# A change to a kernel

A Trainium2 kernel in raw Bass. Each change is traced through the code before it is run; then its result is given, and at the end why.

## The inputs

From the reference program:

~~~python
D_MODEL = 1024
BATCH = 1
SEQ = 256
DEPTH = 2
N_A_LAYERS = DEPTH // 2
N_B_LAYERS = DEPTH - N_A_LAYERS
N_DENSE_LAYERS = (DEPTH + 1) // 2
N_MOE_LAYERS = DEPTH // 2
MLA_HEADS = 8
MLA_NOPE = 64
MLA_ROPE = 32
MLA_V = 64
MLA_QK = MLA_NOPE + MLA_ROPE
MLA_Q_LORA = 384
MLA_KV_LORA = 256
ROPE_BASE = 10000.0
SB_HEADS = 16
SB_KV_HEADS = 4
SB_GROUP = SB_HEADS // SB_KV_HEADS
SB_HEAD_DIM = 64
D_FF = 2816
N_EXPERTS = 8
TOP_K = 2
D_FF_EXPERT = 2816
PLE_DIM = 256
Q_BLOCK = 128
EPS = 1e-6
kernel_name = "yoco_mla_stickbreaking_moe_ple"
~~~

The reference program's inputs, by name, type and shape:

~~~text
x: float32 [1, 256, 1024]
p: float32 [2, 1, 256, 256]
positions: int32 [1, 256]
norm_attn_a: float32 [1, 1024]
w_a_in: float32 [1, 1024, 672]
norm_q_lat: float32 [1, 384]
norm_kv_lat: float32 [1, 256]
w_q_up: float32 [1, 384, 768]
w_kv_up: float32 [1, 256, 1024]
qk_norm_q: float32 [1, 96]
qk_norm_k: float32 [1, 96]
w_a_out: float32 [1, 512, 1024]
norm_kv_shared: float32 [1024]
w_kv_shared: float32 [1024, 512]
norm_attn_b: float32 [1, 1024]
w_q_b: float32 [1, 1024, 1024]
w_o_b: float32 [1, 1024, 1024]
norm_ffn: float32 [2, 1024]
w_ffn_gu: float32 [1, 1024, 5632]
w_ffn_down: float32 [1, 2816, 1024]
w_router: float32 [1, 1024, 8]
w_exp_gu: float32 [1, 8, 1024, 5632]
w_exp_down: float32 [1, 8, 2816, 1024]
norm_ple: float32 [2, 1024]
w_ple_gate: float32 [2, 1024, 1024]
w_ple_up: float32 [2, 256, 1024]
~~~

## The kernel

This version passes the check below. Parts that the changes do not touch are left out, as marked.

~~~python
from contextlib import ExitStack
import math
import numpy as np
import concourse.bass as bass
from concourse import mybir
F32 = mybir.dt.float32
F32R = mybir.dt.float32r
I32 = mybir.dt.int32
ALU = mybir.AluOpType
ACT = mybir.ActivationFunctionType
AX = mybir.AxisListType
P = 128
D = 1024
T = 256
NT = T // P
KD = D // P
# ... lines 17 to 19 left out
QK = NOPE + ROPE
# ... lines 21 to 23 left out
HB, G, HD = 16, 4, 64
FF = 2816
GW = 256
NG = FF // GW
NF = FF // P
E = 8
SLOTS = 96
TILES = (3, 3, 3, 2, 3, 3, 3, 2)
TURN_RANK = (0, 1, 2, 6, 3, 4, 5, 7)
PINNED = 1024.0
GROUPS = ((0, 8), (8, 8), (16, 6))
EUNITS = 35
# ... lines 36 to 39 left out
G_ATTN_A, G_FFN, G_PLE, G_KVS, G_ATTN_B, G_LAT = 0, 8, 24, 40, 48, 56
NGAIN = G_LAT + NLAT
def ring_plan():
# ... lines 43 to 56 left out
    tail = [("ple_up1", 0)] + [("ple_gate1", u) for u in range(4)]
    return order, tail, front
def expert_plan():
    def gu(g):
        return [("gu", g, k) for k in range(KD)]
    def down(g):
        return [("down", g, u) for u in range(GROUPS[g][1] // 2)]
    lead = gu(0) + gu(1)
    rest = down(0) + gu(2) + down(1)
    body = rest + gu(0) + down(2) + gu(1)
    alone = rest + down(2)
    place = {("lead", "gu", 0, k): (2048 * (k + 1)) % (8 * 2048) for k in range(KD)}
    place.update({("lead", "gu", 1, k): 1024 * 17 + 2048 * k for k in range(KD)})
    for kind in ("body", "alone"):
        place.update({(kind, "down", 0, u): 1024 * 16 + 2048 * u for u in range(4)})
        place.update({(kind, "gu", 2, k): 1024 * 24 + 1536 * k if k < 6 else 1536 * (k - 6) for k in range(KD)})
        place.update({(kind, "down", 1, u): 1024 * 3 + 2048 * u for u in range(4)})
        place.update({(kind, "down", 2, u): 1024 * 27 + 2048 * u for u in range(3)})
# ... lines 75 to 79 left out
    free["alone"] = [9, 10, 11, 12, *gu2_first, 2, 3, 4, 5, 24, 25, 26]
    free["body"] = [1, 2, 3, 4, 5, 5, 6, 7, 8, 8, 9, 10, *range(11, 15), *range(15, 23), 24, 25, 26, *range(28, 36)]
    free["end"] = [*free["body"][:16], 24, 25, 26]
    return lead, body, alone, place, free
def build(nc, a, out):
    order, tail, FRONT = ring_plan()
    LEAD, BODY, ALONE, home, place_free = expert_plan()
    DENSE_UNITS = 3 * NG
    place = {k: i for i, k in enumerate(order)}
    unit_no = {k: (i + 1) % 8 if i < 8 else i for i, k in enumerate(LEAD + ALONE)}
    es = ExitStack()
    def sb(name, shape, dt=F32, stack=None):
        return (stack or es).enter_context(nc.sbuf_tensor(name, shape, dt))
    def sem(name):
        return es.enter_context(nc.semaphore(name))
    ps = es.enter_context(nc.psum_tensor("ps", [P, 8, 512], F32))
    h = sb("h", [P, NT, D])
    hs = sb("hs", [P, NT, D])
    hnT = sb("hnT", [P, KD, T])
    junk = sb("junk", [P, D])
    ident = sb("ident", [P, P])
    lower = sb("lower", [P, P])
    before = sb("before", [P, P])
    ones = sb("ones", [P, P])
    slot_no = sb("slot_no", [P, 3, 2 * P])
# ... lines 105 to 110 stand in the diff
    wr = sb("wr", [P, KD, E])
    ffn_gain = sb("ffn_gain", [P, D])
    sumsq = sb("sumsq", [P, 6, NT])
    rstd = sb("rstd", [P, 6, NT])
    mean_sq = sb("mean_sq", [P, 9 * NT, HA])
    newton = sb("newton", [P, HA])
    before_experts = ExitStack()
    ring = sb("ring", [P, NSLOT, SLOT], F32, before_experts)
    ph = ExitStack()
# ... lines 120 to 124 left out
    pos_i = sb("pos_i", [P, NT], I32, ph)
# ... lines 126 to 134 left out
    latT = sb("latT", [P, NLAT, T], F32, ph)
# ... lines 136 to 143 left out
    qkT = sb("qkT", [QK, 2, HA, T], F32, ph)
# ... lines 145 to 149 left out
    numbers = ExitStack()
    slot_no_i = sb("slot_no_i", [P, 3, 2 * P], I32, numbers)
# ... lines 152 to 162 left out
    d_silu = sb("d_silu", [P, 2, T], F32, dense_parts)
    d_h = sb("d_h", [P, 2, T], F32, dense_parts)
    d_high = sb("d_high", [P, 2, T], F32R, dense_parts)
    d_low = sb("d_low", [P, 2, T], F32R, dense_parts)
    dense_parts.close()
    ph.close()
    ph = ExitStack()
    hnT2 = sb("hnT2", [P, KD, T], F32, ph)
    negT = sb("negT", [P, P], F32, ph)
    qTB = sb("qTB", [P, KD, T], F32, ph)
    kTB = sb("kTB", [P, G, T], F32, ph)
    vB = sb("vB", [P, NT, G * HD], F32, ph)
    gates = ExitStack()
    sig0 = sb("sig0", [P, NT, D], F32, gates)
    gates.close()
    zm = sb("zm", [P, 3, 1536], F32, ph)
    sp = sb("sp", [P, 3, 1536], F32, ph)
    oTB = sb("oTB", [P, KD, T], F32, ph)
    ph.close()
    before_experts.close()
    moe = ExitStack()
    wring = sb("wring", [P, 33 * 1024], F32, moe)
    route = ExitStack()
    lg = sb("lg", [P, NT, E], F32, route)
    cmp_gt = sb("cmp_gt", [P, NT, E, E], F32, route)
    cmp_eq = sb("cmp_eq", [P, NT, E, E], F32, route)
    rank = sb("rank", [P, NT, E], F32, route)
    top = sb("top", [P, NT], F32, route)
    ntop = sb("ntop", [P, NT], F32, route)
    picked = sb("picked", [P, NT, E], F32, route)
    gexp = sb("gexp", [P, NT, E], F32, route)
    gsum = sb("gsum", [P, NT], F32, route)
    gate = sb("gate", [P, NT, E], F32, route)
    slot_of = sb("slot_of", [P, NT, E], F32, route)
    load = sb("load", [P, E], F32, route)
    load_rank = sb("load_rank", [P, E], F32, route)
    hot = sb("hot", [P, E, E], F32, route)
    hot_of = sb("hot_of", [P, NT, E, E], F32, route)
    turn_load = sb("turn_load", [P, E], F32, route)
    turn_no = sb("turn_no", [P, E], F32, route)
# ... lines 203 to 210 stand in the diff
    e_silu = sb("e_silu", [P, 6, P], F32, route)
    e_h = sb("e_h", [P, 6, P], F32, route)
    ehT = sb("ehT", [P, 6, P], F32, route)
    ye_high = sb("ye_high", [P, 2, 512], F32R, route)
    ye_low = sb("ye_low", [P, 2, 512], F32R, route)
# ... lines 216 to 223 stand in the diff
    pool_chain, dve_chain, act_chain = map(sem, ("pool_chain", "dve_chain", "act_chain"))
    ident_ready, consts_ready, masks_b_ready = map(sem, ("ident_ready", "consts_ready", "masks_b_ready"))
    gains_T, gains_read, p_T, pT_done = map(sem, ("gains_T", "gains_read", "p_T", "pT_done"))
    sq_done, mean_ready, seed_ready, hs_done, hT_done, hnT_done, h_updated = map(
        sem, ("sq_done", "mean_ready", "seed_ready", "hs_done", "hT_done", "hnT_done", "h_updated"))
    angles_done, trig_done = map(sem, ("angles_done", "trig_done"))
    a_ready, lat_sq_done, lat_scaled, lat_T, latT_done = map(
        sem, ("a_ready", "lat_sq_done", "lat_scaled", "lat_T", "latT_done"))
    q_done, kv_done, kpe_copied, tab_done, q_squared, k_squared, squares_read, qk_ready = map(
        sem, ("q_done", "kv_done", "kpe_copied", "tab_done", "q_squared", "k_squared", "squares_read", "qk_ready"))
    qk_T, qT_done, kT_done, kT_high_done = map(sem, ("qk_T", "qT_done", "kT_done", "kT_high_done"))
    sc_ready, sc_read, exp_done, probs_ready, probs_T, probsT_done, oA_ready, oTA_done, a_out_ready, o_b_ready = map(
        sem, ("sc_ready", "sc_read", "exp_done", "probs_ready", "probs_T", "probsT_done", "oA_ready", "oTA_done", "a_out_ready", "o_b_ready"))
    high_done, low_done = map(sem, ("high_done", "low_done"))
    hn_ready, hn_high_done, hn_low_done = map(sem, ("hn_ready", "hn_high_done", "hn_low_done"))
    d_gu_half, d_gu_first, d_gu, d_silu_done, d_act_done, d_high_done, d_low_done, d_down, d_sum_ready = map(
        sem, ("d_gu_half", "d_gu_first", "d_gu", "d_silu_done", "d_act_done", "d_high_done", "d_low_done", "d_down", "d_sum_ready"))
    gate_ready, up_ready, sig_done = map(sem, ("gate_ready", "up_ready", "sig_done"))
    k_ready, v_ready, qB_ready, kTB_done, vB_done, qTB_done = map(sem, ("k_ready", "v_ready", "qB_ready", "kTB_done", "vB_done", "qTB_done"))
    z_ready, zm_done, ln_done, sp_done, sum_ready, w_done, att_done, oB_ready, oTB_done = map(
        sem, ("z_ready", "zm_done", "ln_done", "sp_done", "sum_ready", "w_done", "att_done", "oB_ready", "oTB_done"))
    lg_ready, top_found, top_done, gexp_done, picked_done, pos_ready, route_done, order_done = map(
        sem, ("lg_ready", "top_found", "top_done", "gexp_done", "picked_done", "pos_ready", "route_done", "order_done"))
    e_pick, e_pickT, e_pickT_done, e_xg, e_xg_done, e_used, e_silu_done, e_act_done = map(
# ... lines 248 to 253 stand in the diff
    def view(pos, k, n):
        return slot_of_unit(pos)[:, 0:k * n].rearrange("p (k n) -> p k n", k=k)
    def rows(w, k0, k1):
        return w.rearrange("(k p) n -> p k n", p=P)[:, k0:k1, :]
    def gu_rows(w, u):
        g, k0 = u // 2, (u % 2) * 4
        return w.rearrange("(k p) (s n) -> p k s n", p=P, s=2)[:, k0:k0 + 4, :, g * GW:(g + 1) * GW]
# ... lines 261 to 267 left out
    def arrivals(units, slot, first=0):
        return sum(16 * (2 if name in TWO_LOADS else 1) for i, (name, _) in enumerate(units) if (first + i) % NSLOT == slot)
    def landed_wait(eng, pos):
        slot = pos % NSLOT
        eng.wait_ge(landed[slot], arrivals(order[:pos + 1], slot))
    def expert_landed(eng, i, n):
        front = arrivals(order, i) if i < NSLOT else 0
        eng.wait_ge(landed[i], front + 16 * (n + 1) if isinstance(n, int) else n * 16 + (front + 16))
    def unit_at(kind, name, g, i):
        start = home[kind, name, g, i]
        n = 1024 if name == "down" else P * GROUPS[g][1]
        return wring[:, start:start + 2 * n].rearrange("p (s n) -> p s n", s=2)
    def expert_dma(sp_, kind, name, g, i, e):
        f0 = GROUPS[g][0]
        if name == "gu":
            w = a["w_exp_gu"][0, bass.ds(e, 1)].rearrange("e k n -> (e k) n").rearrange("(k p) (s n) -> p k s n", p=P, s=2)
            src = w[:, i, :, f0 * P:(f0 + GROUPS[g][1]) * P]
        else:
            w = a["w_exp_down"][0, bass.ds(e, 1)].rearrange("e k n -> (e k) n")
            src = rows(w, f0 + 2 * i, f0 + 2 * i + 2)
        sp_.dma_start(unit_at(kind, name, g, i), src).then_inc(landed[unit_no[name, g, i]], 16)
    def used_count(kind, name, g):
        last_ = {"lead": LEAD, "body": BODY, "alone": ALONE}[kind]
        at = max(j for j, u in enumerate(last_) if u[:2] == (name, g)) + 1
# ... lines 292 to 297 stand in the diff
            "kv_up": (a["w_kv_up"][0], 2, HA * (NOPE + VD), 2), "a_out": (a["w_a_out"][0], 2, D, 4),
            "ffn_down": (a["w_ffn_down"][0], 2, D, NF), "ple_gate0": (a["w_ple_gate"][0], 2, D, KD),
            "ple_up0": (a["w_ple_up"][0], 2, D, 2), "kv_shared": (a["w_kv_shared"], 4, 2 * G * HD, KD),
            "q_b": (a["w_q_b"][0], 2, D, KD), "o_b": (a["w_o_b"][0], 2, D, KD),
        }
        if name == "ffn_gu":
            dst, src = view(pos, 4, 2 * GW), gu_rows(a["w_ffn_gu"][0], u)
            for s in range(2):
                sp_.dma_start(dst[:, :, s * GW:(s + 1) * GW], src[:, :, s, :]).then_inc(landed[pos % NSLOT], 16)
# ... lines 307 to 309 left out
        dst, src = view(pos, k1 - k0, n), rows(w, k0, k1)
        sp_.dma_start(dst, src).then_inc(landed[pos % NSLOT], 16)
    def released(name, u):
        return {
            "a_in": (a_ready, NT), "q_up": (q_done, NT), "kv_up": (kv_done, NT), "a_out": (a_out_ready, NT),
            "ffn_gu": (d_gu if u % 2 else d_gu_half, u // 2 + 1), "ffn_down": (d_down, u + 1), "ple_gate0": (gate_ready, NT),
# ... lines 316 to 328 left out
    def r_norm(k, t):
        return NT * k + t + (3 * NT if k else 0)
    @block.sync
    def _(sp_):
        for t in range(NT):
            sp_.dma_start(h[:, t, :], a["x"][0, t * P:(t + 1) * P, :]).then_inc(x_in[t], 16)
        for i, (w, n, r0) in enumerate((
            ("norm_attn_a", 8, G_ATTN_A), ("norm_ffn", 16, G_FFN), ("norm_ple", 16, G_PLE), ("norm_attn_b", 8, G_ATTN_B),
# ... lines 337 to 343 left out
        for w, gain in enumerate((a["qk_norm_q"], a["qk_norm_k"])):
# ... lines 345 to 348 left out
        sp_.dma_start(ffn_gain[:, :], a["norm_ffn"][1:2, :].to_broadcast([P, D])).then_inc(ffn_gain_in, 16)
# ... lines 350 to 354 left out
        def loads(kind, units, n, e_of, free):
            for i, (name, g, u) in enumerate(units):
                c = place_free[free][i]
                if isinstance(n, int):
                    if EUNITS * n + c:
                        sp_.wait_ge(e_used, EUNITS * n + c)
                else:
                    sp_.wait_ge(e_used, n * EUNITS + c)
                expert_dma(sp_, kind, name, g, u, e_of(i))
        for k, (name, g, u) in enumerate(LEAD):
# ... lines 365 to 367 left out
                sp_.wait_ge(o_b_ready, NT)
            expert_dma(sp_, "lead", name, g, u, 0)
        e = 0
        for n in range(E - 1):
            if n == 0:
                sp_.wait_ge(order_done, 1)
            after = sp_.value_load(expert_at[0:1, n + 1:n + 2], min_val=0, max_val=E - 1)
# ... lines 375 to 384 stand in the diff
                    for base in (1, 2):
                        n = sp_.snap(passes)
                        e = sp_.value_load(expert_at[0:1, bass.ds(i, 1)], min_val=0, max_val=E - 1)
# ... lines 388 to 398 stand in the diff
                sp_.wait_ge(h_updated, 8 + 2 * t + half + 1)
                sp_.dma_start(out[0, t * P:(t + 1) * P, cols], h[:, t, cols]).then_inc(out_sem, 16)
        sp_.wait_ge(out_sem, 16 * 2 * NT)
    @block.gpsimd
    def _(pool):
        chain = [0]
        def link(ins):
            chain[0] += 1
            ins.then_inc(pool_chain, 1)
            pool.wait_ge(pool_chain, chain[0])
        link(pool.memset(ident[:], 0.0))
        pool.affine_select(out=ident[:], in_=ident[:], compare_op=ALU.not_equal, fill=1.0, base=0,
                           pattern=[[-1, P]], channel_multiplier=1).then_inc(ident_ready, 1)
        link(pool.memset(ones[:], 1.0))
        link(pool.affine_select(out=lower[:], in_=ones[:], compare_op=ALU.is_ge, fill=0.0, base=0,
                                pattern=[[-1, P]], channel_multiplier=1))
# ... lines 415 to 428 left out
        for i in range(E):
            link(pool.memset(turn_rank[:, i:i + 1], float(TURN_RANK[i])))
            if i == 0 or TILES[i] < 3:
                link(pool.memset(turn_cap[:, i:i + 1], 32.0 * TILES[i] + (0.0 if i else PINNED)))
# ... lines 433 to 440 left out
    def _(act):
        chain = [0]
        def link(ins):
            chain[0] += 1
            ins.then_inc(act_chain, 1)
            act.wait_ge(act_chain, chain[0])
        def load_ln_exp():
            act.preload_act_table_set("natural_log_exp_and_others")
        def rsqrt_seed(r, dst):
            act.wait_ge(mean_ready, r + 1)
            link(act.activation(dst, mean_sq[:, r, 0:dst.shape[1]], ACT.Ln))
            act.activation(dst, dst, ACT.Exp, scale=-0.5).then_inc(seed_ready, 1)
        def norm_tile(k, t):
# ... lines 454 to 457 left out
            if NT * k + t:
                act.wait_ge(sq_done, NT * k + t)
            act.activation(junk[:], h[:, t, :], ACT.Square, accum_out=sumsq[:, k, t:t + 1]).then_inc(sq_done, 1)
            rsqrt_seed(r_norm(k, t), rstd[:, k, t:t + 1])
        def norm(k):
            for t in range(NT):
                norm_tile(k, t)
# ... lines 465 to 478 left out
        for i in range(2):
            act.wait_ge(p_T, i + 1)
            act.copy(pT[:, i].rearrange("p c t -> p (c t)"), ps[:, 6 + i, :]).then_inc(pT_done, 1)
# ... lines 482 to 504 left out
        for t in range(NT):
            act.wait_ge(qk_T, NT + t + 1)
            act.mul(qkT[:, 1, 4:8, t * P:(t + 1) * P], ps[0:QK, 5 + 2 * t, :].rearrange("p (h n) -> p h n", h=4), nope_gain[:, 1:2]).then_inc(kT_high_done, 1)
        def highs(dst, i):
            for c in range(4):
                act.wait_ge(hn_ready, 4 * i + c + 1)
                t, half = c // 2, c % 2
                act.copy(dst[:, 4 * half:4 * half + 4, t * P:(t + 1) * P], hnT[:, 4 * half:4 * half + 4, t * P:(t + 1) * P]).then_inc(hn_high_done, 1)
        scale = 1.0 / math.sqrt(QK)
        def probs_copy(j):
# ... lines 515 to 518 left out
            act.copy(probsT[:, j % 2], ps[:, b:b + 2, 0:3 * P]).then_inc(probsT_done, 1)
# ... lines 520 to 527 left out
        def outputs_copy(b):
            act.wait_ge(oA_ready, 2 * b + 2)
            act.copy(oTA[:, 2 * b:2 * b + 2, :].rearrange("p c t -> p (c t)"), ps[:, 4 + b, :]).then_inc(oTA_done, 1)
        def high(i):
# ... lines 532 to 535 left out
            act.copy(w_high[:, i % NSPLIT, :], slot_of_unit(pos)).then_inc(high_done, 1)
# ... lines 537 to 552 left out
        for g in range(NG):
            if g:
                high(3 * g + 2)
            for f in range(2):
# ... lines 557 to 559 left out
                act.activation(d_silu[:, f, :], ps[:, 4 + 2 * f, 0:T], ACT.Silu).then_inc(d_silu_done, 1)
            if g < NG - 1:
                high(3 * g + 3)
            for f in range(2):
# ... lines 564 to 566 left out
                act.copy(d_high[:, f, :], d_h[:, f, :]).then_inc(d_high_done, 1)
# ... lines 568 to 572 left out
        for t in range(NT):
            act.wait_ge(gate_ready, t + 1)
            act.activation(sig0[:, t, :], banks(4 + 2 * t, 6 + 2 * t), ACT.Sigmoid).then_inc(sig_done, 1)
# ... lines 576 to 580 left out
        act.copy(vB[:].rearrange("p t d -> p (t d)"), ps[:, 1, :]).then_inc(vB_done, 1)
        def queries_copy(b):
            act.wait_ge(qB_ready, b + 1)
            act.mul(qTB[:, 2 * b:2 * b + 2, :].rearrange("p c t -> p (c t)"), ps[:, 4 + b, :], HD ** -0.5).then_inc(qTB_done, 1)
# ... lines 585 to 605 left out
        norm(4)
# ... lines 607 to 609 left out
        def used(kind, name, g, n):
            c = used_count(kind, name, g)
            act.wait_ge(e_used, EUNITS * n + c if isinstance(n, int) else n * EUNITS + c)
# ... lines 613 to 622 left out
        def turned_low(g, n, nb):
            act.wait_ge(e_T, n * 3 + (g + 1))
            act.copy(ehT[:, 0:nb, :].rearrange("p i n -> p (i n)"), ps[:, 5, 0:nb * P]).then_inc(e_T_low, 1)
        def pick_turned(n, nb):
            act.wait_ge(e_pickT, n + 1)
            act.copy(pickT[:, 0:nb - 1].rearrange("p i n -> p (i n)"), ps[:, 7, 0:(nb - 1) * T]).then_inc(e_pickT_done, 1)
        def result_high(n, kind, nb):
            used(kind, "down", 2, n)
            for part in range(nb - 1):
                act.copy(ye_high[:, part, :], ps[:, 3 + part, :]).then_inc(e_y_high, 4 - nb)
        def first_groups(n, nb):
            silu(0, n, "lead", nb)
# ... lines 635 to 644 stand in the diff
            turned_low(1, n, nb)
            silu(2, n, "body", nb)
            turned_low(2, n, nb)
            silu(0, n + 1, "body", nb2)
            result_high(n, "body", nb)
            turned_low(0, n + 1, nb2)
            pick_turned(n + 1, nb2)
            silu(1, n + 1, "body", nb2)
        act.preload_act_table(ACT.Silu)
# ... lines 654 to 660 stand in the diff
        largest = act.value_load(excess[0:1, E:E + 1], min_val=0, max_val=T)
        with act.If(largest > 0):
            with act.Fori(0, E) as i:
                more = act.value_load(excess[0:1, bass.ds(i, 1)], min_val=0, max_val=T)
                with act.If(more > 0):
                    for base in (1, 2):
                        n = act.snap(passes)
# ... lines 668 to 683 stand in the diff
        def link(ins):
            chain[0] += 1
            ins.then_inc(dve_chain, 1)
            dve.wait_ge(dve_chain, chain[0])
        def means(r, parts):
            c = 0
            for src, width in parts:
                n = src.shape[1]
                ins = dve.tensor_scalar(mean_sq[:, r, c:c + n], src, 1.0 / width, EPS, ALU.mult, ALU.add)
                c += n
            ins.then_inc(mean_ready, 1)
        def correction(r, y):
            m, w = mean_sq[:, r, 0:y.shape[1]], newton[:, 0:y.shape[1]]
            dve.wait_ge(seed_ready, r + 1)
            if y.shape[1] == 1:
                link(dve.tensor_scalar(w, y, y, m, ALU.mult, ALU.mult))
            else:
                link(dve.tensor_tensor(w, y, y, ALU.mult))
                link(dve.tensor_tensor(w, w, m, ALU.mult))
            link(dve.tensor_scalar(w, w, -0.5, 1.5, ALU.mult, ALU.add))
            return w
        def refine(r, y):
            link(dve.tensor_tensor(y, y, correction(r, y), ALU.mult))
        def norm(k, gain, update, dst=hnT, gain2=None, signal=hnT_done, then=None, early=False):
            def root(t):
                r = rstd[:, k, t:t + 1]
                if gain is None:
                    refine(r_norm(k, t), r)
                    ins = dve.scalar_tensor_tensor(out=hs[:, t, :], in0=h[:, t, :], scalar=r, in1=ffn_gain[:], op0=ALU.mult, op1=ALU.mult)
                else:
                    ins = dve.tensor_scalar(hs[:, t, :], h[:, t, :], correction(r_norm(k, t), r), r, ALU.mult, ALU.mult)
                ins.then_inc(hs_done, 1)
            def mean(t):
                dve.wait_ge(sq_done, NT * k + t + 1)
                means(r_norm(k, t), ((sumsq[:, k, t:t + 1], D),))
            def turned(t):
                for half in range(2):
                    f = 2 * t + half
                    dve.wait_ge(hT_done, 4 * k + f + 1)
                    src = ps[:, norm_bank(k, t) + half, :].rearrange("p (c n) -> p c n", c=4)
                    if gain is None:
                        ins = dve.tensor_copy(dst[:, 4 * half:4 * half + 4, t * P:(t + 1) * P], src)
                    for d, g in ((dst, gain), (hnT2, gain2)):
                        if g is None:
                            continue
                        gg = bc(gainT[:, g + 4 * half:g + 4 * half + 4].unsqueeze(2), [P, 4, P])
                        ins = dve.tensor_tensor(d[:, 4 * half:4 * half + 4, t * P:(t + 1) * P], src, gg, ALU.mult)
                    ins.then_inc(signal, 1)
            update(0)
            mean(0)
            root(0)
            if early:
                turned(0)
            update(1)
            mean(1)
            root(1)
            if not early:
                turned(0)
            if then is not None:
                then(0)
            turned(1)
            if then is not None:
                then(1)
        def gains(t):
            if t:
                dve.wait_ge(gains_T, 1)
                dve.tensor_copy(gainT[:], ps[:, 0, 0:NGAIN]).then_inc(gains_read, 1)
# ... lines 751 to 857 left out
        def add_to_h(ready):
            def update(t):
                dve.wait_ge(ready, t + 1)
# ... lines 861 to 867 left out
        def lows(high_part, dst, i):
            def of_tile(t):
                for half in range(2):
                    dve.wait_ge(hn_high_done, 4 * i + 2 * t + half + 1)
                    at = (slice(None), slice(4 * half, 4 * half + 4), slice(t * P, (t + 1) * P))
                    dve.tensor_tensor(dst[at], hnT[at], high_part[at].bitcast(F32), ALU.subtract).then_inc(hn_low_done, 1)
# ... lines 874 to 876 left out
        norm(1, G_FFN, add_to_h(a_out_ready), signal=hn_ready, then=lows(dn_high, dn_low, 0), early=True)
        for g in range(NG):
            low(3 * g + 2)
            for f in range(2):
# ... lines 881 to 883 left out
                dve.tensor_tensor(d_h[:, f, :], d_silu[:, f, :], ps[:, 5 + 2 * f, 0:T], ALU.mult).then_inc(d_act_done, 1)
            if g < NG - 1:
                low(3 * g + 3)
            for f in range(2):
                dve.wait_ge(d_high_done, 2 * g + f + 1)
                dve.tensor_tensor(d_low[:, f, :], d_h[:, f, :], d_high[:, f, :].bitcast(F32), ALU.subtract).then_inc(d_low_done, 1)
# ... lines 890 to 892 left out
        def gated_input(t):
            dve.wait_ge(up_ready, t + 1)
            dve.wait_ge(sig_done, t + 1)
            link(dve.tensor_tensor(sig0[:, t, :], sig0[:, t, :], banks(2 * t, 2 * t + 2), ALU.mult))
            dve.tensor_tensor(h[:, t, :], h[:, t, :], sig0[:, t, :], ALU.add).then_inc(h_updated, 1)
        norm(3, G_ATTN_B, gated_input, hnT, G_KVS, early=True)
        dve.wait_ge(k_ready, NT)
        for g in range(G):
            src = ps[HD * (g % 2):HD * (g % 2) + HD, 0, (g // 2) * T:(g // 2 + 1) * T]
# ... lines 902 to 916 left out
        def log_weights(g):
            dve.wait_ge(sum_ready, g + 1)
            dve.tensor_tensor(zm[:, g % 3, :], zm[:, g % 3, :], banks(4, 7), ALU.subtract).then_inc(w_done, 1)
# ... lines 920 to 935 left out
        norm(4, None, add_to_h(o_b_ready), early=True)
# ... lines 937 to 957 left out
        link(dve.scalar_tensor_tensor(out=slot_of[:], in0=ps[:, 3, 0:NT * E].rearrange("p (t e) -> p t e", t=NT), scalar=1.0,
                                      in1=picked[:], op0=ALU.add, op1=ALU.mult))
        link(dve.tensor_scalar(slot_of[:], slot_of[:], -1.0, None, ALU.add))
        dve.tensor_copy(load[:], ps[:, 2, 0:E]).then_inc(route_done, 1)
        def order_experts():
# ... lines 963 to 979 left out
            dve.tensor_copy(excess[:, 0:E], turn_load[:]).then_inc(order_done, 1)
            for src, dst in ((gate, turn_gate), (slot_of, turn_slot)):
                link(dve.tensor_tensor(hot_of[:], bc(hot[:].unsqueeze(1), [P, NT, E, E]), bc(src[:].unsqueeze(2), [P, NT, E, E]), ALU.mult))
                link(dve.tensor_reduce(dst[:], hot_of[:], AX.X, ALU.add))
            link(dve.tensor_tensor(over_slot[:], turn_slot[:], bc(turn_cap[:].unsqueeze(1), [P, NT, E]), ALU.subtract))
# ... lines 985 to 993 left out
        def turn_picks(n):
            picks(lambda t: turn_slot[:, t, n:n + 1], 0, n, TILES[n])
# ... lines 996 to 998 left out
        def product(g, n, nb):
            dve.wait_ge(e_silu_done, n * 3 + (g + 1))
            if g < 2:
                dve.tensor_tensor(e_h[:, 0:2 * nb].rearrange("p (b c) n -> p b (c n)", b=nb), e_silu[:, 0:2 * nb].rearrange("p (b c) n -> p b (c n)", b=nb),
                                  ps[:, 0:nb, 256:512], ALU.mult).then_inc(e_act_done, 1)
            else:
# ... lines 1005 to 1008 left out
                ins.then_inc(e_act_done, 1)
# ... lines 1010 to 1013 left out
        def result_low(n, nb):
            for part in range(nb - 1):
                dve.wait_ge(e_y_high, n * 2 + (part + 1 if nb == 3 else 2))
                dve.tensor_tensor(ye_low[:, part, :], ps[:, 3 + part, :], ye_high[:, part, :].bitcast(F32), ALU.subtract).then_inc(e_y_low, 4 - nb)
        def add_expert(n, i):
            for t in range(NT):
# ... lines 1020 to 1029 stand in the diff
            nb, nb2 = TILES[n], TILES[n + 1]
            turned_high(1, n, nb)
            product(2, n, nb)
            for half in range(2):
                gathered(n + 1, half, nb2)
            turned_high(2, n, nb)
            product(0, n + 1, nb2)
# ... lines 1037 to 1042 left out
        picks(lambda t: slot_of[:, t, 0:1], 0, 0, TILES[0])
        for half in range(2):
            gathered(0, half, TILES[0])
        order_experts()
        product(0, 0, TILES[0])
        turned_high(0, 0, TILES[0])
        turn_picks(1)
# ... lines 1050 to 1056 stand in the diff
        largest = dve.value_load(excess[0:1, E:E + 1], min_val=0, max_val=T)
        with dve.If(largest > 0):
            with dve.Fori(0, E) as i:
                more = dve.value_load(excess[0:1, bass.ds(i, 1)], min_val=0, max_val=T)
                with dve.If(more > 0):
                    for base in (1, 2):
                        n = dve.snap(passes)
                        picks(lambda t: over_slot[:, t, bass.ds(i, 1)], base, n, 3)
                        for half in range(2):
                            gathered(n, half, 3)
                        product(0, n, 3)
                        turned_high(0, n, 3)
# ... lines 1069 to 1081 stand in the diff
        def wait_unit(pos):
            landed_wait(pe, pos)
        pe.wait_ge(ident_ready, 1)
        pe.wait_ge(gains_in, 16 * 7)
        pe.transpose(ps[:, 0, 0:NGAIN], gains_raw[:, :], ident[0:NGAIN, 0:NGAIN]).then_inc(gains_T, 1)
        def turn_tile(k, t):
            pe.wait_ge(hs_done, NT * k + t + 1)
            for half in range(2):
                for c in range(4):
                    kk = 4 * half + c
                    ins = pe.transpose(ps[:, norm_bank(k, t) + half, c * P:(c + 1) * P], hs[:, t, kk * P:(kk + 1) * P], ident[:])
                ins.then_inc(hT_done, 1)
        def wait_turned(k, t):
            if k == 1:
                pe.wait_ge(hn_low_done, 2 * t + 2)
            else:
                pe.wait_ge(hnT_done, 4 * k + 2 * t + 2 - (4 if k > 1 else 0))
        def norm(k):
            for t in range(NT):
                turn_tile(k, t)
            wait_turned(k, NT - 1)
        for t in range(NT):
            turn_tile(0, t)
        pe.wait_ge(gains_read, 1)
        wa = [view(place[("a_in", k // 3)], min(3, KD - k // 3 * 3), QL + KVL + ROPE)[:, k % 3] for k in range(KD)]
        for t in range(NT):
            wait_turned(0, t)
            for k in range(KD):
                if t == 0 and k % 3 == 0:
                    wait_unit(place[("a_in", k // 3)])
                lhsT = hnT[:, k, t * P:(t + 1) * P]
# ... lines 1113 to 1198 left out
        def project_tile(name, t, b0, src, nk, ready, k0=0, k1=None):
# ... lines 1200 to 1206 left out
            if k == nk - 1:
                ins.then_inc(ready, 1)
# ... lines 1209 to 1216 left out
        def passes3(out, high_l, low_l, high_r, low_r, first, last):
            pe.matmul(out, high_l, high_r, start=first, stop=False)
            pe.matmul(out, high_l, low_r, start=False, stop=False)
            return pe.matmul(out, low_l, high_r, start=False, stop=last)
        def parts(i, k, n):
            return [w[:, i % NSPLIT, 0:k * n].rearrange("p (k n) -> p k n", k=k) for w in (w_high, w_low)]
        def d_gate_up(i, u, g):
            pe.wait_ge(low_done, i + 1)
            wh, wl = parts(i, 4, 2 * GW)
            for f in range(2):
                if u == 0 and g:
                    pe.wait_ge(d_act_done, 2 * (g - 1) + f + 1)
                for s in range(2):
                    cols = slice(s * GW + f * P, s * GW + (f + 1) * P)
                    for kk in range(4):
                        k = 4 * u + kk
                        ins = passes3(ps[:, 4 + 2 * f + s, 0:T], wh[:, kk, cols], wl[:, kk, cols], dn_high[:, k, :], dn_low[:, k, :],
# ... lines 1234 to 1238 left out
        def d_down_part(i, g):
            pe.wait_ge(low_done, i + 1)
            wh, wl = parts(i, 2, D)
            def product(f, t, last=False):
                tok = slice(t * P, (t + 1) * P)
                for half in range(2):
                    cols = slice(half * 512, (half + 1) * 512)
                    ins = passes3(ps[:, 2 * t + half, :], d_high[:, f, tok], d_low[:, f, tok], wh[:, f, cols], wl[:, f, cols],
                                  g == 0 and f == 0, last)
# ... lines 1248 to 1254 left out
            else:
                pe.wait_ge(d_low_done, 2 * NG)
                for t in range(NT):
                    product(0, t)
                    product(1, t, last=True).then_inc(d_sum_ready, 1)
        for i, (name, u) in enumerate(order[DENSE:DENSE_END]):
            if name == "ffn_gu":
# ... lines 1262 to 1271 stand in the diff
        for t in range(NT):
            pe.wait_ge(h_updated, 2 + t + 1)
            ple_up(0, view(place[("ple_up0", 0)], 2, D), t)
            turn_tile(2, t)
        wait_turned(2, 0)
        project_tile("ple_gate0", 0, 4, hnT, KD, gate_ready)
        wait_turned(2, 1)
        project_tile("ple_gate0", 1, 6, hnT, KD, gate_ready, k1=5)
        turn_tile(3, 0)
        project_tile("ple_gate0", 1, 6, hnT, KD, gate_ready, k0=5)
        def z_scores(g):
# ... lines 1283 to 1288 left out
            for t in range(NT):
                for par in range(2):
                    r = slice(par * HD, (par + 1) * HD)
                    pe.matmul(ps[:, par, t * 256:(t + 1) * 256], kTB[r, g, t * P:(t + 1) * P], qTB[r, 2 * g:2 * g + 2, t * P:(t + 1) * P],
                              start=True, stop=True)
            for par in range(2):
                r = slice(par * HD, (par + 1) * HD)
                ins = pe.matmul(ps[:, 2 + par, 0:256], kTB[r, g, 0:P], qTB[r, 2 * g:2 * g + 2, P:T], start=True, stop=True)
# ... lines 1297 to 1299 left out
        for t in range(NT):
            if t:
                turn_tile(3, t)
            wait_turned(3, t)
            tok = slice(t * P, (t + 1) * P)
            for pos in (pkv if t == 0 else ()):
                wait_unit(pos)
            for c in range(2):
                for k in range(KD):
                    ins = pe.matmul(ps[:, 0, c * T + t * P:c * T + (t + 1) * P], view(pkv[k // 4], 4, 512)[:, k % 4, c * P:(c + 1) * P],
                                    hnT2[:, k, tok], start=(k == 0), stop=(k == KD - 1))
# ... lines 1311 to 1317 left out
            if t == 0:
                pe.wait_ge(sig_done, NT)
# ... lines 1320 to 1389 left out
        def gather(k, half, nb):
# ... lines 1391 to 1393 left out
            elif not (isinstance(k, int) and k == 0):
                pe.wait_ge(e_pickT_done, k)
# ... lines 1396 to 1404 left out
        def gate_up(kind, g, n, nb, ks=range(KD)):
            for k in ks:
# ... lines 1407 to 1409 left out
                if k == 0 and not (g == 0 and isinstance(n, int) and n == 0):
                    pe.wait_ge(e_act_done, n * 3 + g)
                first, last = k == 0, k == KD - 1
# ... lines 1413 to 1426 left out
                ins.then_inc(e_used, 1)
        def turn(g, n, nb):
            pe.wait_ge(e_act_done, n * 3 + (g + 1))
# ... lines 1430 to 1447 left out
        def down(kind, g, n, nb, us=None):
            for u in range(GROUPS[g][1] // 2) if us is None else us:
# ... lines 1450 to 1465 left out
                ins.then_inc(e_used, 1)
        def scatter(n, nb):
            pe.wait_ge(e_pickT_done, n + 1)
# ... lines 1469 to 1491 left out
        def last_groups(n, nb):
            down("alone", 0, n, nb)
            gate_up("alone", 2, n, nb, range(0, 4))
            turn(1, n, nb)
            gate_up("alone", 2, n, nb, range(4, KD))
            down("alone", 1, n, nb)
            turn(2, n, nb)
            down("alone", 2, n, nb)
            scatter(n, nb)
        def both_experts(n):
            nb, nb2 = TILES[n], TILES[n + 1]
            down("body", 0, n, nb)
# ... lines 1504 to 1507 left out
            down("body", 1, n, nb, range(0, 2))
            gather(n + 1, 1, nb2)
            down("body", 1, n, nb, range(2, 4))
# ... lines 1511 to 1513 left out
            down("body", 2, n, nb)
            gate_up("body", 1, n + 1, nb2, range(0, 2))
            scatter(n, nb)
            gate_up("body", 1, n + 1, nb2, range(2, 4))
            turn(0, n + 1, nb2)
            turn_pick(n + 1, nb2)
            gate_up("body", 1, n + 1, nb2, range(4, KD))
        first_groups(0, TILES[0])
        for e in range(E - 1):
# ... lines 1523 to 1528 stand in the diff
        with pe.If(largest > 0):
            with pe.Fori(0, E) as i:
                more = pe.value_load(excess[0:1, bass.ds(i, 1)], min_val=0, max_val=T)
                with pe.If(more > 0):
                    for base in (1, 2):
                        n = pe.snap(passes)
# ... lines 1535 to 1556 stand in the diff
        "w_router", "w_exp_gu", "w_exp_down", "norm_ple", "w_ple_gate", "w_ple_up"]
def kernel(**inputs):
    import numpy as _np
    import concourse.bacc as _bacc
    from concourse.bass_utils import run_bass_kernel_spmd as _run
    nc = _bacc.Bacc("TRN2", target_bir_lowering=False, num_devices=1)
    arrays, aps = {}, {}
# ... lines 1564 to 1567 left out
    out = nc.dram_tensor("out", (1, T, D), F32, kind="ExternalOutput").ap()
# ... lines 1569 to 1571 left out
~~~

## The check

Each version is built for the chip and then run in the instruction-level simulator with its race detector on. The run must end, and the outputs must be finite and agree with the reference within bounds. A version can fail by a data race, a semaphore race, a deadlock, NaN or inf, wrong values, a read of memory that it has not written, or a refusal by the build. The simulator fills memory that was never written with NaN and refuses most reads of bytes that still belong to an earlier tile. The race detector takes semaphore waits and drains, with what follows from them, as order. Queue order serves between TensorE's matmuls and transposes, except in the row-tile case below; on another engine it does not order a compute instruction's write after an earlier compute instruction's read, whatever the distance. It also counts as data races, when nothing orders them, two engines on one PSUM bank and 32-partition quadrant, reads included; two matmuls from different row tiles of one tiling mode into one bank and quadrant; and two Pool instructions in which different Q7 cores both read or both write the same 16 partitions, the cores being counted from each operand's start partition. A wait on an engine's compute instruction covers its earlier compute instructions. Most reads of SBUF or PSUM bytes last written under another tensor's name are refused, padding included.

## Change 1, to the kernel above

~~~diff
--- before.py
+++ after.py
@@ -105,6 +105,8 @@
     earlier = sb("earlier", [P, E, E])
     turn_rank = sb("turn_rank", [P, E])
     turn_cap = sb("turn_cap", [P, E])
+    expert_at = sb("expert_at", [P, E], I32)
+    excess = sb("excess", [P, E + 1], I32)
     gains_raw = sb("gains_raw", [NGAIN, P])
     gainT = sb("gainT", [P, NGAIN])
     pT = sb("pT", [P, 2, 2, T])
@@ -203,8 +205,6 @@
     turn_gate = sb("turn_gate", [P, NT, E], F32, route)
     turn_slot = sb("turn_slot", [P, NT, E], F32, route)
     over_slot = sb("over_slot", [P, NT, E], F32, route)
-    expert_at = sb("expert_at", [P, E], I32, route)
-    excess = sb("excess", [P, E + 1], I32, route)
     pick = sb("pick", [P, NT, 2 * P], F32, route)
     pickT = sb("pickT", [P, 2, T], F32R, route)
     xg = sb("xg", [P, KD, SLOTS], F32, route)
@@ -216,8 +216,16 @@
     route.close()
     last = ExitStack()
     sig1 = sb("sig1", [P, NT, D], F32, last)
+    x_high = sb("x_high", [P, KD, T], F32R, last)
+    x_low = sb("x_low", [P, KD, T], F32R, last)
     last.close()
     moe.close()
+    gate1 = ExitStack()
+    gate_high_b = sb("gate_high_b", [P, 2, D], F32R, gate1)
+    below_gate = sb("below_gate", [P, 11 * 1024], F32, gate1)
+    gate_low_part = sb("gate_low_part", [P, KD, D], F32R, gate1)
+    gate_high_a = sb("gate_high_a", [P, 6, D], F32R, gate1)
+    gate1.close()
     x_in = [sem(f"x_in{t}") for t in range(NT)]
     gains_in, ffn_gain_in, qkg_in, pos_in, p_inS, wr_in = map(sem, ("gains_in", "ffn_gain_in", "qkg_in", "pos_in", "p_arrived", "wr_in"))
     landed = [sem(f"landed{i}") for i in range(EUNITS)]
@@ -248,6 +256,8 @@
         sem, ("e_pick", "e_pickT", "e_pickT_done", "e_xg", "e_xg_done", "e_used", "e_silu_done", "e_act_done"))
     e_T, e_T_low, e_T_high, e_y_low, e_y_high, e_scat, e_added = map(
         sem, ("e_T", "e_T_low", "e_T_high", "e_y_low", "e_y_high", "e_scat", "e_added"))
+    t_landed = [sem(f"t_landed{i}") for i in range(len(tail))]
+    t_high, t_low, x_turned, x_high_done, x_low_done = map(sem, ("t_high", "t_low", "x_turned", "x_high_done", "x_low_done"))
     out_sem = sem("out_stored")
     def slot_of_unit(pos):
         return ring[:, pos % NSLOT, :]
@@ -292,6 +302,10 @@
         return at + (0 if kind == "lead" else len(LEAD))
     def tail_view(i):
         return wring[:, 1024 * 11 + 2048 * i:1024 * 11 + 2048 * (i + 1)].rearrange("p (k n) -> p k n", k=2)
+    def gate_high(k):
+        return gate_high_a[:, k] if k < 6 else gate_high_b[:, k - 6]
+    def gate_raw(k):
+        return tail_view(1 + k // 2)[:, k % 2]
     def unit_dma(sp_, name, u, pos):
         src3 = {
             "a_in": (a["w_a_in"][0], 3, QL + KVL + ROPE, KD), "q_up": (a["w_q_up"][0], 2, HA * QK, 3),
@@ -375,10 +389,17 @@
             loads("body", BODY, n, lambda i: after if BODY[i][0] == "gu" and BODY[i][1] < 2 else e, "body" if n else "first")
             e = after
         loads("alone", ALONE, E - 1, lambda i: e, "end")
+        def tail_loads(p):
+            for i, (name, u) in enumerate(tail):
+                sp_.wait_ge(e_used, p * EUNITS - (EUNITS - used_count("alone", "down", 0)))
+                src = rows(a["w_ple_up"][1], 0, 2) if name == "ple_up1" else rows(a["w_ple_gate"][1], 2 * u, 2 * u + 2)
+                sp_.dma_start(tail_view(i), src).then_inc(t_landed[i], 16)
+        tail_loads(E)
         passes = sp_.alloc_register("passes_sp")
         sp_.reg_mov(passes, E)
         largest = sp_.value_load(excess[0:1, E:E + 1], min_val=0, max_val=T)
         with sp_.If(largest > 0):
+            sp_.wait_ge(t_low, KD)
             with sp_.Fori(0, E) as i:
                 more = sp_.value_load(excess[0:1, bass.ds(i, 1)], min_val=0, max_val=T)
                 with sp_.If(more > 0):
@@ -388,11 +409,7 @@
                         loads("lead", LEAD, n, lambda i: e, "lead")
                         loads("alone", ALONE, n, lambda i: e, "alone")
                         sp_.reg_add(passes, passes, 1)
-        n = sp_.snap(passes)
-        for i, (name, u) in enumerate(tail):
-            sp_.wait_ge(e_used, n * EUNITS - (EUNITS - used_count("alone", "down", 0)))
-            src = rows(a["w_ple_up"][1], 0, 2) if name == "ple_up1" else rows(a["w_ple_gate"][1], 2 * u, 2 * u + 2)
-            sp_.dma_start(tail_view(i), src).then_inc(landed[i], 16)
+            tail_loads(sp_.snap(passes))
         for t in range(NT):
             for half in range(2):
                 cols = slice(half * 512, (half + 1) * 512)
@@ -635,10 +652,19 @@
             turned_low(0, n, nb)
             pick_turned(n, nb)
             silu(1, n, "lead", nb)
-        def last_groups(n, nb):
+        def gate_highs(p, ks, again=0):
+            for k in ks:
+                act.wait_ge(t_landed[1 + k // 2], 16 * (1 + again))
+                act.wait_ge(e_used, p * EUNITS - (EUNITS - len(LEAD) - (4 if k < 3 else 6 if k < 6 else 12)))
+                act.mul(gate_high(k), gate_raw(k), gainT[:, G_PLE + 8 + k:G_PLE + 9 + k]).then_inc(t_high, 1)
+        def last_groups(n, nb, p=None):
             turned_low(1, n, nb)
             silu(2, n, "alone", nb)
+            if p is not None:
+                gate_highs(p, range(0, 4))
             turned_low(2, n, nb)
+            if p is not None:
+                gate_highs(p, range(4, KD))
             result_high(n, "alone", nb)
         def both_experts(n):
             nb, nb2 = TILES[n], TILES[n + 1]
@@ -654,7 +680,7 @@
         first_groups(0, TILES[0])
         for e in range(E - 1):
             both_experts(e)
-        last_groups(E - 1, TILES[E - 1])
+        last_groups(E - 1, TILES[E - 1], E)
         act.wait_ge(order_done, 1)
         passes = act.alloc_register("passes_act")
         act.reg_mov(passes, E)
@@ -668,16 +694,22 @@
                         first_groups(n, 3)
                         last_groups(n, 3)
                         act.reg_add(passes, passes, 1)
+            gate_highs(act.snap(passes), range(KD), again=1)
         n = act.snap(passes)
+        for t in range(NT):
+            for half in range(2):
+                act.wait_ge(x_turned, 2 * t + half + 1)
+                act.copy(x_high[:, 4 * half:4 * half + 4, t * P:(t + 1) * P], ps[:, 3 + 2 * t + half, :].rearrange("p (c n) -> p c n", c=4)).then_inc(x_high_done, 1)
         load_ln_exp()
         for t in range(NT):
             act.wait_ge(e_added, n * 2 - (1 - t))
             norm_tile(5, t)
         act.preload_act_table(ACT.Sigmoid)
         for t in range(NT):
+            act.wait_ge(hs_done, 5 * NT + t + 1)
             for half in range(2):
                 act.wait_ge(gate_ready, NT + 2 * t + half + 1)
-                act.activation(sig1[:, t, half * 512:(half + 1) * 512], ps[:, 4 + 2 * t + half, :], ACT.Sigmoid).then_inc(sig_done, 1)
+                act.activation(sig1[:, t, half * 512:(half + 1) * 512], ps[:, 3 + 2 * t + half, :], ACT.Sigmoid, scale=rstd[:, 5, t:t + 1]).then_inc(sig_done, 1)
     @block.vector
     def _(dve):
         chain = [0]
@@ -1020,10 +1052,19 @@
                 dve.wait_ge(e_scat, n * 2 + (t + 1))
                 dve.scalar_tensor_tensor(out=h[:, t, :], in0=banks(3 + 2 * t, 5 + 2 * t), scalar=turn_gate[:, t, bass.ds(i, 1)], in1=h[:, t, :],
                                          op0=ALU.mult, op1=ALU.add).then_inc(e_added, 1)
-        def last_groups(n, i, nb):
+        def gate_lows(ks, again=0):
+            for k in ks:
+                dve.wait_ge(t_high, KD * again + k + 1)
+                dve.scalar_tensor_tensor(out=gate_low_part[:, k], in0=gate_raw(k), scalar=gainT[:, G_PLE + 8 + k:G_PLE + 9 + k],
+                                         in1=gate_high(k).bitcast(F32), op0=ALU.mult, op1=ALU.subtract).then_inc(t_low, 1)
+        def last_groups(n, i, nb, main=False):
             turned_high(1, n, nb)
             product(2, n, nb)
+            if main:
+                gate_lows(range(0, 4))
             turned_high(2, n, nb)
+            if main:
+                gate_lows(range(4, KD))
             result_low(n, nb)
             add_expert(n, i)
         def both_experts(n):
@@ -1050,7 +1091,7 @@
         product(1, 0, TILES[0])
         for n in range(E - 1):
             both_experts(n)
-        last_groups(E - 1, E - 1, TILES[E - 1])
+        last_groups(E - 1, E - 1, TILES[E - 1], main=True)
         dve.wait_ge(order_done, 1)
         passes = dve.alloc_register("passes_dve")
         dve.reg_mov(passes, E)
@@ -1069,13 +1110,24 @@
                         product(1, n, 3)
                         last_groups(n, i, 3)
                         dve.reg_add(passes, passes, 1)
-        norm(5, G_PLE + 8, lambda t: None)
+            gate_lows(range(KD), again=1)
+        for t in range(NT):
+            for half in range(2):
+                dve.wait_ge(x_high_done, 2 * t + half + 1)
+                at = (slice(None), slice(4 * half, 4 * half + 4), slice(t * P, (t + 1) * P))
+                dve.tensor_tensor(x_low[at], ps[:, 3 + 2 * t + half, :].rearrange("p (c n) -> p c n", c=4), x_high[at].bitcast(F32),
+                                  ALU.subtract).then_inc(x_low_done, 1)
+        for t in range(NT):
+            dve.wait_ge(sq_done, 5 * NT + t + 1)
+            means(r_norm(5, t), ((sumsq[:, 5, t:t + 1], D),))
+            r = rstd[:, 5, t:t + 1]
+            dve.tensor_tensor(r, r, correction(r_norm(5, t), r), ALU.mult).then_inc(hs_done, 1)
         for t in range(NT):
             dve.wait_ge(up_ready, NT + t + 1)
             for half in range(2):
                 cols = slice(half * 512, (half + 1) * 512)
                 dve.wait_ge(sig_done, NT + 2 * t + half + 1)
-                link(dve.tensor_tensor(sig1[:, t, cols], sig1[:, t, cols], ps[:, 2 * t + half, :], ALU.mult))
+                link(dve.tensor_tensor(sig1[:, t, cols], sig1[:, t, cols], ps[:, (0, 1, 2, 7)[2 * t + half], :], ALU.mult))
                 dve.tensor_tensor(h[:, t, cols], h[:, t, cols], sig1[:, t, cols], ALU.add).then_inc(h_updated, 1)
     @block.tensor
     def _(pe):
@@ -1262,10 +1314,10 @@
                 d_gate_up(i, u % 2, u // 2)
             else:
                 d_down_part(i, u)
-        def ple_up(i, w, t):
+        def ple_up(i, w, t, up_banks=(0, 1, 2, 3)):
             for half in range(2):
                 for c in range(2):
-                    ins = pe.matmul(ps[:, 2 * t + half, :], pT[:, i, c, t * P:(t + 1) * P], w[:, c, half * 512:(half + 1) * 512],
+                    ins = pe.matmul(ps[:, up_banks[2 * t + half], :], pT[:, i, c, t * P:(t + 1) * P], w[:, c, half * 512:(half + 1) * 512],
                                     start=(c == 0), stop=(c == 1))
             ins.then_inc(up_ready, 1)
         wait_unit(place[("ple_up0", 0)])
@@ -1523,6 +1575,8 @@
             both_experts(e)
         last_groups(E - 1, TILES[E - 1])
         pe.wait_ge(order_done, 1)
+        preps = pe.alloc_register("preps_pe")
+        pe.reg_mov(preps, 1)
         passes = pe.alloc_register("passes_pe")
         pe.reg_mov(passes, E)
         largest = pe.value_load(excess[0:1, E:E + 1], min_val=0, max_val=T)
@@ -1535,22 +1589,30 @@
                         first_groups(n, 3)
                         last_groups(n, 3)
                         pe.reg_add(passes, passes, 1)
+            pe.reg_add(preps, preps, 1)
         n = pe.snap(passes)
-        expert_landed(pe, 0, n)
-        for t in range(NT):
+        ready = pe.snap(preps)
+        pe.wait_ge(t_landed[0], ready * 16)
+        pe.wait_ge(e_act_done, n * 3)
+        pe.wait_ge(e_pickT_done, n)
+        for t in range(NT):
+            ple_up(1, tail_view(0), t, (0, 1, 2, 7))
             pe.wait_ge(e_added, n * 2 - (1 - t))
-            ple_up(1, tail_view(0), t)
-            turn_tile(5, t)
-        for t in range(NT):
-            wait_turned(5, t)
-            for k in range(KD):
-                if t == 0 and k % 2 == 0:
-                    expert_landed(pe, 1 + k // 2, n)
-                for half in range(2):
-                    ins = pe.matmul(ps[:, 4 + 2 * t + half, :], hnT[:, k, t * P:(t + 1) * P], tail_view(1 + k // 2)[:, k % 2, half * 512:(half + 1) * 512],
-                                    start=(k == 0), stop=(k == KD - 1))
-                    if k == KD - 1:
-                        ins.then_inc(gate_ready, 1)
+            for half in range(2):
+                for c in range(4):
+                    k = 4 * half + c
+                    ins = pe.transpose(ps[:, 3 + 2 * t + half, c * P:(c + 1) * P], h[:, t, k * P:(k + 1) * P], ident[:])
+                ins.then_inc(x_turned, 1)
+        pe.wait_ge(t_low, ready * KD)
+        for t in range(NT):
+            pe.wait_ge(x_low_done, 2 * t + 2)
+            tok = slice(t * P, (t + 1) * P)
+            for half in range(2):
+                cols = slice(half * 512, (half + 1) * 512)
+                for k in range(KD):
+                    ins = passes3(ps[:, 3 + 2 * t + half, :], x_high[:, k, tok], x_low[:, k, tok], gate_high(k)[:, cols], gate_low_part[:, k, cols],
+                                  k == 0, k == KD - 1)
+                ins.then_inc(gate_ready, 1)
     es.close()
 _INS = ["x", "p", "positions", "norm_attn_a", "w_a_in", "norm_q_lat", "norm_kv_lat", "w_q_up", "w_kv_up", "qk_norm_q", "qk_norm_k",
         "w_a_out", "norm_kv_shared", "w_kv_shared", "norm_attn_b", "w_q_b", "w_o_b", "norm_ffn", "w_ffn_gu", "w_ffn_down",
~~~

### Trace

1. Inventory, in diff order.
- `expert_at` and `excess` leave `route` and become permanent.
- `x_high` and `x_low` join `sig1` in `last`. A stack `gate1` is laid over the place of `wring`: `gate_high_b`, `below_gate`, `gate_low_part`, `gate_high_a`.
- New semaphores: five `t_landed`, then `t_high`, `t_low`, `x_turned`, `x_high_done`, `x_low_done`.
- Helpers `gate_high(k)` and `gate_raw(k)` appear.
- SP: `tail_loads(E)` runs before the overflow branch, and `tail_loads(sp_.snap(passes))` inside it, after a wait on `t_low`.
- ACT: `gate_highs` in the last expert, `x_high` copies from banks 3-6, sigmoid with `scale=rstd`.
- DVE: `gate_lows`, `x_low`, a bare rstd refinement instead of `norm(5)`, up banks (0,1,2,7).
- PE: `up_banks`, register `preps`, transposes of `h`, `passes3` for the gate.

2. Layout of `gate1`, in Ki words from the base. `before_experts` closes before `moe` opens and `moe` closes before `gate1` opens, so the bases agree. `gate_high_b` is 0-2, `below_gate` 2-13, `gate_low_part` 13-21, `gate_high_a` 21-27. `gate_raw(k)` is `tail_view(1 + k // 2)[:, k % 2]`, at 11+2(1+k//2)+(k%2) = 13+k. `gate_low_part[:, k]` is also 13+k, so the subtraction is elementwise in place. Reads of raw bytes go through `wring`, as does their DMA; reads of the low part use its writer's name. `tail_view(0)` is 11-13, under the never-written `below_gate`. No name is crossed.

3. May the highs overwrite expert weights? In the last expert, base count is 35*7 = 245, lead uses 16. For k<3 the wait is 280-(35-16-4) = 265, after down 0 (16-24), which holds 21-24. For k=3..5 it is 267: gu2 units 0 and 1, at 24-27, are used. For k=6,7 it is 273: all eight gu2 units, units 6 and 7 being at 0-3, are used. Down 1 sits at 3-11 and down 2 at 27-33, outside. Tail loads wait for 265 and write 11-21, clear of both. The counts fit exactly.

4. Can the last expert deadlock? SP issues its alone loads, the last waiting for 245+26, then the tail. PE reaches 273 after `turn(1...)`, which needs product 1. ACT has done `turned_low(1)` and `silu(2)` before `gate_highs(p, range(0, 4))`, so gate-up 2 is already complete. DVE finishes `product(2...)` before waiting for `t_high`. PE's down 1 needs the turned group 1, already copied. The second half, k=4..7, waits for 267 or 273, both met. No cycle.

5. DVE low against ACT high: DVE waits for `t_high` k+1, which follows ACT's read of the raw bytes and its `t_landed` wait. PE waits for `t_low` 8, covering ACT's writes through DVE's waits. Gain column `G_PLE + 8 + k` lies along the row partitions loaded for chunk k, so W is scaled by row correctly.

6. Overlay of `last` on `route`, in bytes. Without the two moved tensors, `pick` starts near 2520, `pickT` 4568, `xg` 6616, `e_silu` 9688, `e_h` 12760, `ehT` 15832, `ye_high` 18904, `ye_low` 23000 to 27096. `x_high` takes 8192-16384 and `x_low` 16384-24576. Could x_high hit live expert data? ACT waits for `x_turned` 1; PE issued that transpose after scatter and after `e_added` 15. A wait on it covers every PE read of `xg`, `e_h`, `ehT` and `ye_*`. DVE's reads of `e_silu` are covered by `pe.wait_ge(e_act_done, n * 3)`, its reads of `ye_high` through scatter. `x_low` follows by `x_high_done`. `turn_gate` is still read by DVE for t=1, but lies under `sig1`, written only after `hs_done`. `excess` is out of the overlay, so late `value_load`s are safe.

7. Space: the permanent part is about 44,000 bytes, `wring` 135,168, route 27,096: about 206,300 of about 212,800, hardly altered by the move. `last` holds 24,576, less than route, and `gate1` is smaller than `wring`. The early phases grow by 68 bytes without padding, and their total cannot be formed from the printed lines.

8. PSUM banks. `ple_up` t=0 writes 0 and 1 after `e_act_done` 24, so silu and product reads are over. Bank 7 for t=1 has `e_pickT_done` 8. Transposes t=0 write 3,4 after `e_added` 15; t=1 write 5,6 after 16. Meanwhile DVE reads 5,6 for t=1 and ACT reads a bank already signalled. DVE reads bank 3+2t+half only after the matching `x_high_done`, so the two readers do not meet. Gate matmuls return to those banks after `x_low_done` 2t+2. DVE's (0,1,2,7) matches `up_banks`. Bank use is separated.

9. The norm. `sq_done` reaches 11 then 12; r = 16, 17 fits `mean_sq` rows 0-17. Question: does t=1 overwrite `newton` while the unlinked `tensor_tensor(r, r, ...)` of t=0 reads it? DVE's later `means` increments `mean_ready`, ACT waits for 18 and sends `seed_ready`, and DVE waits for that before writing. A wait on the later DVE instruction covers the earlier read. `hs_done` stood at 10, so ACT's waits for 11 and 12 are right. The body lines 454 to 457 of `norm_tile` are left out.

10. Formula: `x_high` plus `x_low` is the transposed raw h; the product with gain*W scaled by per-token rstd equals the old gate, since output partitions are tokens. The Trainium skill's ScalarE page allows a `[128,1]` scale. `ident` and h are both F32. `gate_ready` was 2, so waits for 3..6 match four increments. `h` is rewritten only after `sig_done`, which follows both transposes and squares.

11. Overflow branch, if taken: SP waits for `t_low` 8 before lead loads overwrite highs, lows and 11-13. Tail unit 0's `t_landed[0]` is not among those waits. Its copy was issued before units 1-4 on SP's queue, and all split over 16 engines. The skill's DMA page says an engine's increment lands only after its earlier writes, so full `t_landed[1]` covers unit 0 on the chip. The second pass uses `16 * (1 + again)`, `KD * again` and `ready` 2, consistently. Whether the inputs take this branch cannot be seen.

12. Other engine legality: DVE takes one PSUM input in each new form, and F32R outputs are written by ACT and DVE themselves before `passes3`. Semaphores in printed lines total about 155 of the 256 on the core, of which some are reserved.

13. Weighing. No certain fault was met. The riskiest access is `gate_high` written over live weight slots while the last expert runs; `act.wait_ge(e_used, p * EUNITS - (EUNITS - len(LEAD) - ...))` closes it. The residual risk is the overflow branch's unit 0 and the unseen lines. The forecast is a pass.

Verdict before the run: it passes the check (chance of passing: 82 in 100).

### Result

The version passed the check. It also gave the right result on a Trainium2 chip.

## Why change 1 passed

A near version failed with a data race:

~~~text
RaceCondition: Single-core race (core 0)
WRITE(sig1) without proper synchronization with prior op READ(excess) which is SP_sequencer instruction #655, but this WRITE is only synchronized with SP_sequencer instructions through #653.
Prior Instruction I-1801 :  SP TensorLoad out=[R[SP_tmp_load_excess_1800]] in=[dt.int32@excess_set+8:[[9, 1], [1, 1]]] 
Current Instruction I-3308 : ACT Activation wait:S[gate_ready]>=4 out=[dt.float32@sig1_set+512:[[2048, 128], [1, 512]]] in=[dt.float32@ps_set+2048:[[4096, 128], [1, 512]], 0, dt.float32@rstd_set+10:[[12, 128], [1, 1]], 0] func=ActivationFunctionType.Sigmoid  update:S[sig_done]++1
~~~

From that version to this one:

~~~diff
--- before.py
+++ after.py
@@ -106,4 +106,6 @@
     turn_rank = sb("turn_rank", [P, E])
     turn_cap = sb("turn_cap", [P, E])
+    expert_at = sb("expert_at", [P, E], I32)
+    excess = sb("excess", [P, E + 1], I32)
     gains_raw = sb("gains_raw", [NGAIN, P])
     gainT = sb("gainT", [P, NGAIN])
@@ -204,6 +206,4 @@
     turn_slot = sb("turn_slot", [P, NT, E], F32, route)
     over_slot = sb("over_slot", [P, NT, E], F32, route)
-    expert_at = sb("expert_at", [P, E], I32, route)
-    excess = sb("excess", [P, E + 1], I32, route)
     pick = sb("pick", [P, NT, 2 * P], F32, route)
     pickT = sb("pickT", [P, 2, T], F32R, route)
~~~

The weak place is SP's `largest = sp_.value_load(excess[0:1, E:E + 1], ...)`. The change issues `tail_loads(E)` before it. On the path without overflow, no later SP instruction signals the engines before `sig1` is written, so nothing tells them that SP has read `excess`.

In the near version `excess` still stood in `route`, under `sig1`. By the printed shapes, without padding, 638 words precede it, so element 8 is word 646. ACT's write for t=0, half=1 covers words 512 to 1023. The message names exactly this pair: `READ(excess)` by the SP TensorLoad and `WRITE(sig1)` at `sig1_set+512`, ordered after SP only through #653, while the read is #655.

This version declares `excess` and `expert_at` outside `route`, so `sig1` no longer covers them.

The starting kernel kept them in `route` safely. SP's tail DMAs followed the read, and PE waited for them by `expert_landed` before the gate matmuls whose `gate_ready` released the Sigmoid. PE, ACT and DVE each load `excess` before their own later work in that chain; SP alone lost its signal.

The deciding rule, that another engine's reuse of bytes needs a semaphore path from the earlier read, comes from the message and the check's text.

The trace in hindsight. The forecast was right. Step 6 decided it: "`excess` is out of the overlay, so late `value_load`s are safe". It did not show that `tail_loads(E)` now precedes SP's read and so removes the old order, and step 13 ranked `gate_high` as the riskiest access instead.

Step 12 is false in "DVE takes one PSUM input in each new form": `gate_lows` and the rstd refinement take none; the `x_low` subtraction takes one, and so does the changed multiply of `sig1` by `ps[:, (0, 1, 2, 7)[2 * t + half], :]`.

Step 9 rested partly on left-out lines of `norm_tile`, and step 7 on an early-phase total that is not printed. The pass shows that the build found space. Step 11 argued the overflow branch from the DMA page; whether these inputs take it is not shown, so the overflow path stays not run as far as the page shows.

To carry over. When a change issues an engine's last signalled work before one of its register loads, check whether a later tensor is laid over the loaded bytes and whether any wait still covers that load.
